# Two-layer transformer trunk with memory attention, gating and feed-forward blocks

A Trainium2 kernel in raw Bass, and a series of changes to it. Each change is traced through the code, then its result is given.

SP streams the weights in units of two halves through the four slots of `raw`. For each half ScalarE writes a float32r copy into `w_hi`, and the residual `raw - w_hi` goes into `w_lo`; VectorE forms it, except for the halves chosen by `on_pool`, which GpSimd takes. The tensor engine multiplies hi and lo parts of activations and weights into three PSUM accumulators, three products per pair of tiles, and counts each finished half on `half_used`. Ordering between engines is by explicit semaphores, among them `raw_loaded` for the loads, `hi_ready`, `lo_ready` and `pool_lo` for the split, and `half_used` to release the four slots of `w_hi` and `w_lo`.

## The inputs

The reference program's inputs, by name, type and shape:

~~~text
x: float32 [1, 256, 2048]
mem: float32 [1, 256, 2048]
norm_mix: float32 [2, 2048]
w_in: float32 [2, 2048, 9216]
gate_b: float32 [2, 3, 2048]
sgu_norm: float32 [2, 128]
sgu_w: float32 [2, 4, 128, 128]
sgu_b: float32 [2, 4, 128]
q_norm: float32 [2, 128]
k_norm: float32 [2, 128]
mem_norm: float32 [2, 2048]
w_mem_kv: float32 [2, 2048, 1024]
mq_norm: float32 [2, 128]
mk_norm: float32 [2, 128]
w_br_sgu: float32 [2, 512, 2048]
w_br_attn: float32 [2, 1024, 2048]
w_br_mem: float32 [2, 512, 2048]
w_out: float32 [2, 2048, 2048]
norm_ffn: float32 [2, 2048]
w_gate_up: float32 [2, 2048, 11264]
w_down: float32 [2, 5632, 2048]
~~~

## The kernel

This version passes the check below. Parts that the changes do not touch are left out, as marked.

~~~python
from contextlib import ExitStack
import numpy as np
import concourse.bass as bass
from concourse import mybir
F32 = mybir.dt.float32
F32R = mybir.dt.float32r
I32 = mybir.dt.int32
ALU = mybir.AluOpType
ACT = mybir.ActivationFunctionType
AX_X = mybir.AxisListType.X
P = 128
DEPTH = 2
D = 2048
SEQ = 256
TB = SEQ // P
HD = 128
N_Q, N_KV, N_MEM = 8, 2, 4
GROUP = N_Q // N_KV
N_HEADS = N_MEM + N_Q
SGU_G = 4
D_FF = 5632
N_BRANCH = 3
EPS = 1e-6
GRID_W = 64
ROPE_THETA = 10000.0
SCALE = float(HD) ** -0.5
COLS = 512
KT = D // P
UNIT_KT = 4
HALF_KT = 2
UNIT = UNIT_KT * COLS
HALF = HALF_KT * COLS
NC = D // COLS
FULL = KT // HALF_KT
RAW_SLOTS = 4
DMA_RING = 2048
SPLIT_SLOTS = 4
ACT_GROUPS = D_FF // COLS
PART = 4
LAST = ACT_GROUPS - 2 * PART
SQ = 32
QUADS = P // SQ
MEMROW_UNIT, XT_UNIT, X_UNIT = RAW_SLOTS + 2, RAW_SLOTS + 3, 3 * RAW_SLOTS
TR_Y0 = 6 + NC
U_AT, U_OUT = 18, 38
MEM_V_KT, KV_V_KT = 10, 14
PARTS = ((0, PART), (PART, PART), (2 * PART, LAST))
EARLY = NC - 1
X_ACC = (0, 1, 2, 0)
WARM_UP = 5
SEED = float(0x5F3759DF)
def units_of(w, chunk):
    k = w.shape[0] // (UNIT_KT * P)
    return (w[:, chunk * COLS:(chunk + 1) * COLS].reshape(k, UNIT_KT, P, COLS)
            .transpose(0, 2, 1, 3).reshape(k, P, UNIT))
# ... lines 56 to 81 left out
N_UNITS = (2 * KT + 6 * KT + 3 * NC * KT + NC * (4 + 4 + 8) + NC * KT + 2 * ACT_GROUPS * KT
           + NC * D_FF // P) // UNIT_KT
MEM_UNIT = N_UNITS - 3 * NC * PART
FFN_ORDER = [("a", 0)]
# ... lines 86 to 89 left out
FFN_ACC = {name: (2, 0, 1)[i % 3] for i, name in enumerate(FFN_ORDER)}
LAST_ACC = FFN_ACC[len(PARTS) - 1, NC - 1]
V_MEM, V_MIX, V_FFN, V_MQ, V_MK, V_SGUB = 0, KT, 2 * KT, 3 * KT, 3 * KT + 1, 3 * KT + 2
N_VEC = V_SGUB + SGU_G
HEADS_AT = 8 * FULL
POOL_FROM, POOL_TO = HEADS_AT + (NC + 1 + 9) * FULL, HEADS_AT + (NC + 1 + 9 + 2 + NC) * FULL + 12
BIAS_FREE = [HEADS_AT + FULL * c + 4 for c in range(1, NC + 1)]
for c_ in range(NC - 1):
    BIAS_FREE += [HEADS_AT + FULL * (5 + 3 * c_) + 4, HEADS_AT + FULL * (5 + 3 * c_) + 11]
def on_pool(h):
    r = h % (2 * N_UNITS)
    return r % 4 == 0 and POOL_FROM <= r < POOL_TO
POOL_HALVES = [h for h in range(DEPTH * 2 * N_UNITS) if on_pool(h)]
def pool_before(h):
    return sum(1 for p_ in POOL_HALVES if p_ < h)
class Counts:
    def __init__(self):
        self.n = {}
    def add(self, name, k=1):
        self.n[name] = self.n.get(name, 0) + k
    def at(self, name, more=0, times=1):
        return self.n.get(name, 0) * times + more
def trunk(nc, weights, x_in, xT_in, mem_in, memT_in, vecs_in, gains_in, sguT_in, rope_in, bias_in, out):
    with ExitStack() as ctx:
        def sb(name, shape, dt=F32):
            return ctx.enter_context(nc.sbuf_tensor(name, shape, dt))
        def psum(name, shape):
            return ctx.enter_context(nc.psum_tensor(name, shape, F32))
        def sem(name):
            return ctx.enter_context(nc.semaphore(name))
        raw = sb("raw", [P, RAW_SLOTS, UNIT])
        w_hi = sb("w_hi", [P, SPLIT_SLOTS, HALF], F32R)
        w_lo = sb("w_lo", [P, SPLIT_SLOTS, HALF], F32R)
        a_hi = sb("a_hi", [P, KT, SEQ], F32R)
        a_lo = sb("a_lo", [P, KT, SEQ], F32R)
        b_hi = sb("b_hi", [P, KT, SEQ], F32R)
        b_lo = sb("b_lo", [P, KT, SEQ], F32R)
        x = sb("x", [P, TB, D])
        y = sb("y", [P, TB * D])
        rows = sb("rows", [P, 6, TB, COLS])
        mem_v = sb("mem_v", [P, TB, COLS])
        mem_kT = sb("mem_kT", [P, N_MEM, SEQ])
        mem_qT = sb("mem_qT", [P, N_MEM, SEQ])
        kT = sb("kT", [P, N_KV, SEQ])
        qT = sb("qT", [P, N_Q, SEQ])
        prob_b = sb("prob_b", [P, TB, SEQ])
        rope = sb("rope", [P, 2, TB, HD])
        turns = sb("turn", [P, 4, TB, HD])
        vecs_all = sb("vecs_all", [P, DEPTH, N_VEC])
        ident = sb("ident", [P, P])
        bias = sb("bias", [P, 2, COLS])
        stats = sb("stats", [P, 192])
        R_U, R_V, R_KV, R_MQ, R_Q = 0, 1, 2, 3, 4
        R_MK, R_TMP = R_Q, R_Q + 1
        y_rows = y[:, :].rearrange("p (t n) -> p t n", t=TB)
        xT = x[:, :, :].rearrange("p t d -> p (t d)").rearrange("p (k s) -> p k s", k=KT)
        memT = y[:, :].rearrange("p (k s) -> p k s", k=KT)
        mem_rows = rows[:, 0:4, :, :].rearrange("p a t n -> p (a t n)").rearrange("p (t n) -> p t n", t=TB)
        uT = rows[:, R_V, :, :].rearrange("p t n -> p (t n)").rearrange("p (k s) -> p k s", k=SGU_G)
        yT = [rows[:, r, :, :].rearrange("p t n -> p (t n)").rearrange("p (k s) -> p k s", k=4)
              for r in (R_MQ, R_KV, R_Q, R_TMP)]
        v_rows = rows[:, R_KV, :, N_KV * HD:COLS]
        sguT = qT[:, 0:2, :].rearrange("p a b -> p (a b)")
        gains = qT[:, 2:4, :].rearrange("p a b -> p (a b)")[:, 0:3 * HD]
        rs_mem, rs_x, rs_ffn = stats[:, 0:2], stats[:, 2:4], stats[:, 4:6]
        ss_mem, ss_x, ss_sum = stats[:, 6:8], stats[:, 8:10], stats[:, 10:12]
        ss_ffn = stats[:, 12:20].rearrange("p (t c) -> p t c", t=TB)
        ss, rs, newton, guess = stats[:, 20:28], stats[:, 28:36], stats[:, 140:164], stats[:, 164:188]
        kv_ss, q_ss = stats[:, 112:116], stats[:, 116:140]
        q_scale = stats[:, 52:76].rearrange("p (g t h) -> p g t h", g=3, t=TB)
        top = stats[:, 76:80].rearrange("p (b t) -> p b t", t=TB)
        low = stats[:, 80:84].rearrange("p (b t) -> p b t", t=TB)
        den = stats[:, 84:88].rearrange("p (b t) -> p b t", t=TB)
        inv = stats[:, 88:92].rearrange("p (b t) -> p b t", t=TB)
        roles = [((a_hi, a_lo), (b_hi, b_lo)), ((b_hi, b_lo), (a_hi, a_lo))]
        acc = [psum(f"acc{i}", [P, TB, COLS]) for i in range(3)]
        tr = psum("tr", [P, 4, SEQ])
        scores = acc[2]
        pT_ps = tr[:, 0:2, :]
        oT_ps = tr[:, 2:4, :]
        raw_loaded = [sem(f"raw_loaded{s}") for s in range(RAW_SLOTS)]
        hi_ready, lo_ready, half_used = sem("hi_ready"), sem("lo_ready"), sem("half_used")
        pool_lo = sem("pool_lo")
        taken = [sem(f"taken{i}") for i in range(3)]
        tr_done, tr_free = sem("tr_done"), sem("tr_free")
        op_hi = sem("op_hi")
        heads_turned, u_turned = sem("heads_turned"), sem("u_turned")
        mem_ready, head_ready = sem("mem_ready"), sem("head_ready")
        rows_ready = sem("rows_ready")
        sig_ready = sem("sig_ready")
        sgu_done, sums_done, rs_ready = sem("sgu_done"), sem("sums_done"), sem("rs_ready")
        mem_loaded = [sem(f"mem_loaded{s}") for s in range(FULL)]
        second_loaded = [sem(f"second_loaded{s}") for s in range(RAW_SLOTS)]
        quarter_loaded, first_hi, first_ready = sem("quarter_loaded"), sem("first_hi"), sem("first_ready")
        first_op = sem("first_op")
        tail_ready = sem("tail_ready")
        y_turned, y_ready = sem("y_turned"), sem("y_ready")
        xT_loaded, h_ready = sem("xT_loaded"), sem("h_ready")
        x_loaded, memrow_loaded = sem("x_loaded"), sem("memrow_loaded")
        vecs_loaded, rope_loaded, layer_loaded = sem("vecs_loaded"), sem("rope_loaded"), sem("layer_loaded")
        bias_loaded, bias_used = [sem("bias_loaded0"), sem("bias_loaded1")], sem("bias_used")
        ident_ready = sem("ident_ready")
        scored, low_ready, exp_done = sem("scored"), sem("low_ready"), sem("exp_done")
        inv_ready, prob_ready = sem("inv_ready"), sem("prob_ready")
        pT_done, pT_hi, pT_ready, oT_done = sem("pT_done"), sem("pT_hi"), sem("pT_ready"), sem("oT_done")
        v_hi_ready, v_ready, u_ready = sem("v_hi_ready"), sem("v_ready"), sem("u_ready")
        stored, x_final = sem("stored"), sem("x_final")
        load_step = sem("load_step")
        def prob(a):
            return rows[:, R_Q, :, 0:SEQ] if a % 2 == 0 else prob_b[:, :, :]
        def probT(m, a):
            return m[:, TB * (a % 2):TB * (a % 2) + TB, :]
        def value_kt(a):
            return MEM_V_KT + a if a < N_MEM else KV_V_KT + (a - N_MEM) // GROUP
        def by_token(m, kt0, heads):
            return m[:, kt0:kt0 + heads, :].rearrange("p h (t d) -> p t h d", t=TB)
        def by_value_head(v):
            return v.rearrange("p t (h d) -> p t h d", d=HD)
        def head_kt(a):
            return SGU_G + a
        def columns(c):
            return slice(c * COLS, (c + 1) * COLS) if isinstance(c, int) else bass.ds(c * COLS, COLS)
        def kts(j):
            return slice(4 * j, 4 * j + 4) if isinstance(j, int) else bass.ds(j * 4, 4)
        block = ctx.enter_context(nc.Block())
        @block.sync
        def _(sp):
            stream = weights.rearrange("l u p n -> (l u) p n")
            def load_memory(s):
                kt = slice(s * HALF_KT, (s + 1) * HALF_KT)
                sp.dma_start(memT[:, kt, :], memT_in[:, kt, :]).then_inc(mem_loaded[s], 16)
            def load_unit(u):
                s = u % RAW_SLOTS
                freed = 2 * (u - RAW_SLOTS) + 2
                sp.wait_ge(lo_ready, freed - pool_before(freed))
                if on_pool(freed - 2):
                    sp.wait_ge(pool_lo, pool_before(freed))
                sp.dma_start(raw[:, s, :], stream[u]).then_inc(raw_loaded[s], 16)
            sp.dma_start(raw[:, 0, 0:COLS], stream[0, :, 0:COLS]).then_inc(raw_loaded[0], 16)
            sp.dma_start(raw[:, 0, COLS:HALF], stream[0, :, COLS:HALF]).then_inc(quarter_loaded, 16)
            for s in range(RAW_SLOTS):
                if s > 0:
                    sp.dma_start(raw[:, s, 0:HALF], stream[s, :, 0:HALF]).then_inc(raw_loaded[s], 16)
                    load_memory(2 * s)
                sp.dma_start(raw[:, s, HALF:], stream[s, :, HALF:]).then_inc(second_loaded[s], 16)
                if s > 0:
                    load_memory(2 * s + 1)
            for u in range(RAW_SLOTS, DEPTH * N_UNITS):
                if u == MEMROW_UNIT:
                    sp.dma_start(mem_rows, mem_in.rearrange("b (t p) d -> p (b t) d", p=P)).then_inc(memrow_loaded, 16)
                if u == XT_UNIT:
                    sp.dma_start(xT, xT_in).then_inc(xT_loaded, 16)
                if u == X_UNIT:
                    sp.wait_ge(h_ready, NC)
                    sp.dma_start(x[:, :, :], x_in.rearrange("b (t p) d -> p (b t) d", p=P)).then_inc(x_loaded, 16)
                if u == MEM_UNIT:
                    sp.wait_ge(tr_done, TR_Y0)
                    for s in range(FULL):
                        load_memory(s)
                load_unit(u)
            out_rows = out.rearrange("b (t p) d -> p (b t) d", p=P)
            for c in range(NC - 1):
                sp.wait_ge(x_final, c + 1)
                sp.dma_start(out_rows[:, :, columns(c)], x[:, :, columns(c)]).then_inc(stored, 16)
            sp.wait_ge(x_final, NC)
            sp.dma_start(out_rows[:, 0, columns(NC - 1)], x[:, 0, columns(NC - 1)]).then_inc(stored, 16)
            sp.wait_ge(x_final, NC + 1)
            sp.dma_start(out_rows[:, 1, D - COLS:D - COLS // 2], x[:, 1, D - COLS:D - COLS // 2]).then_inc(stored, 16)
            sp.wait_ge(stored, 16 * (NC - 1 + TB + 1))
        @block.gpsimd
        def _(pool):
            n = Counts()
            pool.memset(prob_b[:, :, :], 0.0).then_inc(ident_ready, 1)
            pool.memset(ident[:, :], 0.0).then_inc(ident_ready, 1)
            pool.wait_ge(ident_ready, 2)
            pool.affine_select(out=ident[:, :], in_=ident[:, :], compare_op=ALU.not_equal, fill=1.0,
                               base=0, pattern=[[-1, P]], channel_multiplier=1).then_inc(ident_ready, 1)
            def load_bias(k, layer):
                pool.wait_ge(bias_used, n.at("bias", 1))
                pool.sem_inc(load_step, 1)
                pool.dma_start(bias[:, k % 2, :], bias_in[layer, k:k + 1, :].to_broadcast([P, COLS])
                               ).then_inc(bias_loaded[k % 2], 16)
                n.add("bias")
            def scale_head(a):
                pool.wait_ge(inv_ready, n.at("head", 1))
                pool.tensor_tensor(prob(a), prob(a), inv[:, a % 2, :].unsqueeze(2).to_broadcast([P, TB, SEQ]),
                                   ALU.mult).then_inc(prob_ready, 1)
                n.add("head")
            def split_to(position):
                while n.n.get("half", 0) < position:
                    h = n.n.get("half", 0)
                    if on_pool(h):
                        pool.wait_ge(hi_ready, h + 1)
                        pool.tensor_tensor(w_lo[:, h % SPLIT_SLOTS, :],
                                           raw[:, h // 2 % RAW_SLOTS, h % 2 * HALF:(h % 2 + 1) * HALF],
                                           w_hi[:, h % SPLIT_SLOTS, :].bitcast(F32), ALU.subtract
                                           ).then_inc(pool_lo, 1)
                    n.add("half")
            pool.wait_ge(half_used, FULL)
            pool.sem_inc(load_step, 1)
            pool.dma_start(rope[:, :, :, :], rope_in).then_inc(rope_loaded, 16)
            for layer in range(DEPTH):
                pool.wait_ge(scored, n.at("head", 1))
                pool.sem_inc(load_step, 1)
                pool.dma_start(sguT, sguT_in[layer]).then_inc(layer_loaded, 16)
                pool.dma_start(gains, gains_in[layer].to_broadcast([P, 3 * HD])).then_inc(layer_loaded, 16)
                load_bias(0, layer)
                load_bias(1, layer)
                at = layer * 2 * N_UNITS
                for a in range(N_HEADS):
                    split_to(at + HEADS_AT + 2 * a + 10)
                    scale_head(a)
                    if a in (3, 7, 11):
                        load_bias(2 + a // 4, layer)
                for k in range(5, N_BRANCH * NC):
                    split_to(at + BIAS_FREE[k - 2] + 1)
                    load_bias(k, layer)
                split_to(at + 2 * N_UNITS)
        @block.tensor
        def _(pe):
            n = Counts()
            def half(acc_i, hi, lo, kt, first, last):
                at = n.at("half")
                slot = at % SPLIT_SLOTS
                for k in range(HALF_KT):
                    if at == 0 and k == 0:
                        pe.wait_ge(first_op, 1)
                        pe.wait_ge(first_ready, 1)
                    elif k == 0 and on_pool(at):
                        pe.wait_ge(pool_lo, pool_before(at + 1))
                    elif k == 0 or at == 0:
                        pe.wait_ge(lo_ready, at + 1 - pool_before(at + 1))
                    if at == 0 and k == 1:
                        pe.wait_ge(mem_ready, 1)
                    wh = w_hi[:, slot, k * COLS:(k + 1) * COLS]
                    wl = w_lo[:, slot, k * COLS:(k + 1) * COLS]
                    for t in range(TB):
                        o = acc[acc_i][:, t, :]
                        tok = slice(t * P, (t + 1) * P)
                        pe.matmul(o, hi[:, kt + k, tok], wh, start=first and k == 0, stop=False)
                        pe.matmul(o, hi[:, kt + k, tok], wl, start=False, stop=False)
                        mm = pe.matmul(o, lo[:, kt + k, tok], wh, start=False, stop=last and k == HALF_KT - 1)
                mm.then_inc(half_used, 1)
                n.add("half")
            def last_pair(acc_i, hi, lo, kt):
                at = n.at("half")
                for t in range(TB):
                    o = acc[acc_i][:, t, :]
                    tok = slice(t * P, (t + 1) * P)
                    for h in range(2):
                        if t == 0:
                            pe.wait_ge(lo_ready, at + h + 1 - pool_before(at + h + 1))
                        for k in range(HALF_KT):
                            wh = w_hi[:, (at + h) % SPLIT_SLOTS, columns(k)]
                            wl = w_lo[:, (at + h) % SPLIT_SLOTS, columns(k)]
                            row = kt + h * HALF_KT + k
                            pe.matmul(o, hi[:, row, tok], wh, start=False, stop=False)
                            pe.matmul(o, hi[:, row, tok], wl, start=False, stop=False)
                            mm = pe.matmul(o, lo[:, row, tok], wh, start=False, stop=h == 1 and k == HALF_KT - 1)
                    if t == 0:
                        mm.then_inc(tail_ready, 1)
                mm.then_inc(half_used, 2)
                n.add("half", 2)
            def chunk(acc_i, hi, lo, halves=FULL, kt=0, first=0, upto=None, need=()):
                if first == 0:
                    pe.wait_ge(taken[acc_i], n.at(f"acc{acc_i}", 1))
                    n.add(f"acc{acc_i}")
                for h in range(first, halves if upto is None else upto):
                    if h in need:
                        pe.wait_ge(tr_free, n.at("tr", 1 - need[h]))
                    half(acc_i, hi, lo, kt + h * HALF_KT, h == 0, h == halves - 1)
            def transposes(src, blocks=4):
                pe.wait_ge(tr_free, n.at("tr", 1))
                for b in range(blocks):
                    for t in range(TB):
                        tp = pe.transpose(tr[:, b, t * P:(t + 1) * P], src(b, t), ident[:, :])
                tp.then_inc(tr_done, 1)
                n.add("tr")
            def rows_at(r):
                return lambda b, t: rows[:, r, t, b * HD:(b + 1) * HD]
            def x_at(c):
                return lambda b, t: x[:, t, c * COLS + b * P:c * COLS + (b + 1) * P]
            def y_at(c):
                return lambda b, t: y_rows[:, t, c * COLS + b * P:c * COLS + (b + 1) * P]
            def wait_rows():
                n.add("rows")
                pe.wait_ge(rows_ready, n.at("rows"))
            def wait_taken(acc_i):
                pe.wait_ge(taken[acc_i], n.at(f"acc{acc_i}", 1))
            def head_scores(a):
                if a >= 2:
                    pe.wait_ge(exp_done, n.at("head", -1))
                for t in range(TB):
                    tok = slice(t * P, (t + 1) * P)
                    if a < N_MEM:
                        q_, k_ = mem_qT[:, a, tok], mem_kT[:, a, :]
                    else:
                        q_, k_ = qT[:, a - N_MEM, tok], kT[:, (a - N_MEM) // GROUP, :]
# ... lines 388 to 390 left out
            def head_turn(a):
                pe.wait_ge(prob_ready, n.at("turned", 1))
                if a == 0:
                    pe.wait_ge(tr_free, n.at("tr", 1))
                else:
                    pe.wait_ge(pT_ready, n.at("turned"))
# ... lines 397 to 422 left out
            for layer in range(DEPTH):
                A, B = roles[layer]
# ... lines 425 to 429 left out
                if layer > 0:
                    n.add("tr", 2)
                for h in range(FULL):
                    chunk(1, *B, first=h, upto=h + 1)
# ... lines 434 to 442 left out
                chunk(1, *A)
                n.add("tr")
                chunk(0, *A, upto=6)
                wait_rows()
# ... lines 447 to 483 left out
                def y_wait(c):
                    pe.wait_ge(y_ready, NC * layer + c + 1)
# ... lines 486 to 492 left out
                for c in range(2, NC):
                    chunk(X_ACC[c], *B)
                n.add("tr", NC)
                first, second = FFN_ACC["a", 0], FFN_ACC["b", 0]
                chunk(first, *A, upto=2 * EARLY, need={0: 3, 2: 2, 4: 1})
# ... lines 498 to 500 left out
                for p, (j0, groups) in enumerate(PARTS):
                    for j in range(j0, j0 + groups):
                        if j > 0:
                            chunk(FFN_ACC["b", j], *A)
                        n.add("tr")
                        if j + 1 < ACT_GROUPS:
                            chunk(FFN_ACC["a", j + 1], *A)
# ... lines 508 to 512 left out
                    else:
# ... lines 514 to 518 left out
                        for c in range(2, NC):
                            if layer < DEPTH - 1 or c < NC - 1:
                                chunk(acc_of[c], *B, halves=halves)
                            else:
                                chunk(acc_of[c], *B, halves=halves, upto=halves - 2)
                                last_pair(acc_of[c], *B, (halves - 2) * HALF_KT)
        @block.scalar
        def _(act):
            n = Counts()
            act.dma_start(vecs_all[:, :, :], vecs_in).then_inc(vecs_loaded, 16)
            for s in range(2):
                kt = slice(s * HALF_KT, (s + 1) * HALF_KT)
                act.dma_start(memT[:, kt, :], memT_in[:, kt, :]).then_inc(mem_loaded[s], 16)
            def split(halves):
                for _ in range(halves):
                    h = n.n.get("half", 0)
                    slot, part = h // 2 % RAW_SLOTS, h % 2
                    if part == 0:
                        act.wait_ge(raw_loaded[slot], 16 * (h // (2 * RAW_SLOTS) + 1))
                    elif h < 2 * RAW_SLOTS:
                        act.wait_ge(second_loaded[slot], 16)
                    if h >= SPLIT_SLOTS:
                        act.wait_ge(half_used, h - SPLIT_SLOTS + 1)
                    act.activation(w_hi[:, h % SPLIT_SLOTS, :], raw[:, slot, part * HALF:(part + 1) * HALF],
                                   ACT.Copy).then_inc(hi_ready, 1)
                    n.add("half")
            def chunk_done(lead):
                act.wait_ge(half_used, n.at("half", -lead))
            def wait_tr():
                n.add("tr")
                act.wait_ge(tr_done, n.at("tr"))
            def op_gain(hi, kt0, gain):
                wait_tr()
                for k in range(kt0, kt0 + 4):
                    last = act.activation(hi[:, k, :], tr[:, k - kt0, :], ACT.Copy,
                                          scale=vecs_all[:, layer, gain + k:gain + k + 1])
                last.then_inc(op_hi, 1)
            def op_first(kt0):
                for k in range(kt0, kt0 + 4):
                    last = act.activation(a_hi[:, k, :], xT[:, k, :], ACT.Copy,
                                          scale=vecs_all[:, 0, V_MIX + k:V_MIX + k + 1])
                last.then_inc(op_hi, 1)
            def op_mem(of, s):
                act.wait_ge(mem_loaded[s], 16 * (of + 1))
                for kt in range(s * HALF_KT, (s + 1) * HALF_KT):
                    last = act.activation(roles[of][1][0][:, kt, :], memT[:, kt, :], ACT.Copy,
                                          scale=vecs_all[:, of, V_MEM + kt:V_MEM + kt + 1])
                last.then_inc(op_hi, 1)
            def op_plain(hi):
                wait_tr()
                act.activation(hi, tr[:, :, :], ACT.Copy).then_inc(op_hi, 1)
            def turn_out(dst, scale=1.0, blocks=4):
                wait_tr()
                act.activation(dst, tr[:, 0:blocks, :], ACT.Copy, scale=scale).then_inc(tr_free, 1)
            def take_out(acc_i, r, func, sums=None, spare=None):
                chunk_done(4)
                if sums is not None:
                    heads = sums.shape[1] // TB
                    for t in range(TB):
                        for g in range(heads):
                            act.activation(rows[:, spare, t, g * HD:(g + 1) * HD],
                                           acc[acc_i][:, t, g * HD:(g + 1) * HD], ACT.Square,
                                           scale=rs_x[:, t:t + 1], accum_out=sums[:, t * heads + g:t * heads + g + 1])
                for t in range(TB):
                    last = act.activation(rows[:, r, t, :], acc[acc_i][:, t, :], func, scale=rs_x[:, t:t + 1])
                last.then_inc(taken[acc_i], 1)
                n.add(f"acc{acc_i}")
            def wait_taken(acc_i):
                n.add(f"acc{acc_i}")
                act.wait_ge(taken[acc_i], n.at(f"acc{acc_i}", 1))
            def head_exp(a):
# ... lines 590 to 592 left out
                for t in range(TB):
                    last = act.activation(prob(a)[:, t, :], scores[:, a % 2, t * SEQ:(t + 1) * SEQ], ACT.Exp,
                                          bias=low[:, a % 2, t:t + 1],
                                          scale=q_scale[:, a // 4, t, a % 4:a % 4 + 1],
                                          accum_out=den[:, a % 2, t:t + 1])
                last.then_inc(exp_done, 1)
                n.add("head")
            def head_pT(a):
                act.wait_ge(pT_done, n.at("pT", 1))
                if a >= 2:
                    act.wait_ge(oT_done, n.at("pT", -1))
                act.activation(probT(m_hi, a), pT_ps, ACT.Copy).then_inc(pT_hi, 1)
                n.add("pT")
            def head_out(a):
                act.wait_ge(oT_done, n.at("oT", 1))
                act.activation(m_hi[:, head_kt(a), :], oT_ps[:, a % 2, :], ACT.Copy).then_inc(op_hi, 1)
                n.add("oT")
            def row_sums(src, t, out_):
                return act.activation(mem_rows[:, t, :], src[:, t, :], ACT.Square, accum_out=out_[:, t:t + 1])
            for layer in range(DEPTH):
                (h_hi, h_lo), (m_hi, m_lo) = roles[layer]
                if layer == 0:
                    act.wait_ge(ident_ready, 1)
                    act.activation(stats[:, 110:111], prob_b[:, 0, 0:1], ACT.Copy)
                    act.wait_ge(raw_loaded[0], 16)
                    act.activation(w_hi[:, 0, 0:COLS], raw[:, 0, 0:COLS], ACT.Copy).then_inc(first_hi, 1)
                    act.wait_ge(vecs_loaded, 16)
                    act.wait_ge(mem_loaded[0], 16)
                    for kt in range(HALF_KT):
                        act.activation(b_hi[:, kt, :], memT[:, kt, :], ACT.Copy,
                                       scale=vecs_all[:, 0, V_MEM + kt:V_MEM + kt + 1]).then_inc(op_hi, 1)
                    act.wait_ge(quarter_loaded, 16)
                    act.activation(w_hi[:, 0, COLS:HALF], raw[:, 0, COLS:HALF], ACT.Copy).then_inc(hi_ready, 1)
                    n.add("half")
                    for s in range(1, FULL):
# ... lines 628 to 672 left out
                split(2)
                turn_out(mem_kT[:, :, :], vecs_all[:, layer, V_MK:V_MK + 1])
                split(2)
                take_out(1, R_V, ACT.Gelu)
                act.activation(by_token(m_hi, MEM_V_KT, N_MEM), by_value_head(mem_v[:, :, :]), ACT.Copy
                               ).then_inc(v_hi_ready, 1)
                split(4)
                split(4)
                take_out(0, R_KV, ACT.Copy, kv_ss, R_TMP)
                split(8)
                take_out(1, R_MQ, ACT.Copy, q_ss[:, 0:8], R_Q)
                split(8)
                take_out(0, R_Q, ACT.Copy, q_ss[:, 8:16], R_TMP)
                split(4)
                for s in range((NC + 1) * FULL):
                    split(1)
                    if s == 3:
                        take_out(1, R_Q + 1, ACT.Copy, q_ss[:, 16:24], R_V)
                    if s == 11:
                        act.activation(by_token(m_hi, KV_V_KT, N_KV), by_value_head(v_rows), ACT.Copy
                                       ).then_inc(v_hi_ready, 1)
                    if s % 2 == 0 and 0 <= (s - 8) // 2 < N_HEADS:
# ... lines 695 to 699 left out
                    if s == U_OUT:
                        act.wait_ge(u_turned, n.at("layer", 1))
                        act.activation(m_hi[:, 0:SGU_G, :], uT, ACT.Copy
                                       ).then_inc(op_hi, 1)
                n.add("acc0", NC // 2)
# ... lines 705 to 721 left out
                def op_y(c):
                    act.wait_ge(y_turned, NC * layer + c + 1)
                    act.activation(m_hi[:, 4 * c:4 * c + 4, :], yT[c], ACT.Copy).then_inc(op_hi, 1)
                split(2)
                op_y(0)
# ... lines 727 to 732 left out
                def x_sums(c):
                    wait_taken(X_ACC[c])
                    for t in range(TB):
                        last = act.activation(rows[:, R_Q, t, :], x[:, t, columns(c)], ACT.Square,
                                              accum_out=ss_ffn[:, t, c:c + 1])
                    last.then_inc(sums_done, 1)
# ... lines 739 to 754 left out
                def sigmoid_inner(j, ahead=4, behind=4):
                    split(ahead)
                    chunk_done(4)
                    for t in range(TB):
                        last = act.activation(rows[:, R_U, t, :], acc[FFN_ACC["a", j]][:, t, :], ACT.Sigmoid,
                                              scale=rs_ffn[:, t:t + 1])
                    last.then_inc(sig_ready, 1)
                    split(behind)
# ... lines 763 to 791 left out
        def _(dve):
# ... lines 793 to 796 left out
            def split(halves):
                for _ in range(halves):
                    h = n.n.get("half", 0)
                    slot, part = h // 2 % RAW_SLOTS, h % 2
                    dve.wait_ge(hi_ready, n.at("half", 1))
                    if not on_pool(h):
                        dve.tensor_tensor(w_lo[:, h % SPLIT_SLOTS, :], raw[:, slot, part * HALF:(part + 1) * HALF],
# ... lines 804 to 806 left out
            def chunk_done(lead=4):
                dve.wait_ge(half_used, n.at("half", -lead))
            def wait_hi():
                n.add("op")
                dve.wait_ge(op_hi, n.at("op"))
            def op_gain(hi, lo, kt0, gain):
                wait_hi()
                for k in range(kt0, kt0 + 4):
                    last = dve.scalar_tensor_tensor(out=lo[:, k, :], in0=tr[:, k - kt0, :],
                                                    scalar=vecs_all[:, layer, gain + k:gain + k + 1],
                                                    in1=hi[:, k, :].bitcast(F32), op0=ALU.mult, op1=ALU.subtract)
                last.then_inc(tr_free, 1)
            def op_first(kt0):
                wait_hi()
                for k in range(kt0, kt0 + 4):
                    last = dve.scalar_tensor_tensor(out=a_lo[:, k, :], in0=xT[:, k, :],
                                                    scalar=vecs_all[:, 0, V_MIX + k:V_MIX + k + 1],
                                                    in1=a_hi[:, k, :].bitcast(F32), op0=ALU.mult, op1=ALU.subtract)
                last.then_inc(h_ready, 1)
            def op_mem(of, s):
                wait_hi()
                hi, lo = roles[of][1]
                for kt in range(s * HALF_KT, (s + 1) * HALF_KT):
                    last = dve.scalar_tensor_tensor(out=lo[:, kt, :], in0=memT[:, kt, :],
                                                    scalar=vecs_all[:, of, V_MEM + kt:V_MEM + kt + 1],
                                                    in1=hi[:, kt, :].bitcast(F32), op0=ALU.mult, op1=ALU.subtract)
                last.then_inc(mem_ready, 1)
            def rows_of(r):
                return rows[:, r, :, :]
            def x_of(c):
                return x[:, :, columns(c)]
            def turn_heads(dst, of, part):
                for pq in range(QUADS):
                    src = of[pq * SQ:(pq + 1) * SQ, :, :].rearrange("p t (k f i) -> p t k f i", f=QUADS, i=SQ)
                    to = dst[part * SQ:(part + 1) * SQ, :, :].rearrange("p k (t q i) -> p t k q i", t=TB, q=QUADS)
                    last = dve.transpose(to[:, :, :, pq, :], src[:, :, :, part, :])
                return last
            def turn(of, part):
                if part == 0:
                    dve.drain()
                    dve.wait_ge(tr_free, n.at("tr", 1))
                    n.add("tr")
                for pq in range(QUADS):
# ... lines 850 to 854 left out
            def op_plain(kt):
                wait_hi()
                dve.tensor_tensor(m_lo[:, kt, :], tr[:, :, :], m_hi[:, kt, :].bitcast(F32), ALU.subtract
                                  ).then_inc(tr_free, 1)
# ... lines 859 to 877 left out
            def by_head(r, heads=4):
                return rows[:, r, :, 0:heads * HD].rearrange("p t (h d) -> p t h d", h=heads)
            def head_sums(r, tmp, heads=4):
                dve.tensor_tensor(by_head(tmp, heads), by_head(r, heads), by_head(r, heads), ALU.mult)
                dve.drain()
                dve.tensor_reduce(ss[:, 0:TB * heads].rearrange("p (t h) -> p t h", h=heads), by_head(tmp, heads),
                                  AX_X, ALU.add)
                dve.drain()
            def head_norm(r, heads=4):
                by = rs[:, 0:TB * heads].rearrange("p (t h) -> p t h", h=heads).unsqueeze(3)
                return dve.tensor_tensor(by_head(r, heads), by_head(r, heads),
                                         by.to_broadcast([P, TB, heads, HD]), ALU.mult)
# ... lines 890 to 921 left out
            def take_scaled(acc_i, dst, factor):
                chunk_done()
                for t in range(TB):
                    last = dve.tensor_scalar(dst[:, t, :], acc[acc_i][:, t, :], factor[:, t:t + 1], None, ALU.mult)
                last.then_inc(taken[acc_i], 1)
                n.add(f"acc{acc_i}")
# ... lines 928 to 938 left out
            def take_x(acc_i, c):
                xc = x[:, :, columns(c)]
                last = dve.tensor_tensor(xc, acc[acc_i][:, :, :], xc, ALU.add)
                n.add(f"acc{acc_i}")
                return last
            def wait_taken(acc_i):
                n.add(f"acc{acc_i}")
                dve.wait_ge(taken[acc_i], n.at(f"acc{acc_i}", 1))
# ... lines 947 to 955 left out
            def head_lo(a):
                dve.wait_ge(pT_hi, n.at("pT", 1))
                dve.tensor_tensor(probT(m_lo, a), pT_ps, probT(m_hi, a).bitcast(F32), ALU.subtract
                                  ).then_inc(pT_ready, 1)
                n.add("pT")
            def values_lo(kt0, heads, src):
                n.add("v")
                dve.wait_ge(v_hi_ready, n.at("v"))
                dve.tensor_tensor(by_token(m_lo, kt0, heads), by_value_head(src),
                                  by_token(m_hi, kt0, heads).bitcast(F32), ALU.subtract).then_inc(v_ready, 1)
            def head_inv(a):
                dve.wait_ge(exp_done, n.at("inv", 1))
                dve.reciprocal(inv[:, a % 2, :], den[:, a % 2, :]).then_inc(inv_ready, 1)
                n.add("inv")
            def head_out(a):
                wait_hi()
                dve.tensor_tensor(m_lo[:, head_kt(a), :], oT_ps[:, a % 2, :], m_hi[:, head_kt(a), :].bitcast(F32),
                                  ALU.subtract).then_inc(head_ready, 1)
            def turn_tables():
                dve.wait_ge(rope_loaded, 16)
# ... lines 976 to 986 left out
            for layer in range(DEPTH):
                (h_hi, h_lo), (m_hi, m_lo) = roles[layer]
                if layer == 0:
                    dve.wait_ge(first_hi, 1)
                    dve.tensor_tensor(w_lo[:, 0, 0:COLS], raw[:, 0, 0:COLS], w_hi[:, 0, 0:COLS].bitcast(F32),
                                      ALU.subtract).then_inc(first_ready, 1)
                    dve.wait_ge(vecs_loaded, 16)
                    for kt, done in ((0, first_op), (1, mem_ready)):
                        wait_hi()
                        dve.scalar_tensor_tensor(out=b_lo[:, kt, :], in0=memT[:, kt, :],
                                                 scalar=vecs_all[:, 0, V_MEM + kt:V_MEM + kt + 1],
                                                 in1=b_hi[:, kt, :].bitcast(F32), op0=ALU.mult,
                                                 op1=ALU.subtract).then_inc(done, 1)
                    dve.wait_ge(hi_ready, 1)
                    dve.tensor_tensor(w_lo[:, 0, COLS:HALF], raw[:, 0, COLS:HALF], w_hi[:, 0, COLS:HALF].bitcast(F32),
                                      ALU.subtract).then_inc(lo_ready, 1)
                    n.add("half")
                    for s in range(1, FULL):
# ... lines 1005 to 1176 left out
                def wait_sig():
                    n.add("sig")
                    dve.wait_ge(sig_ready, n.at("sig"))
                def turn_y(c, part):
                    last = turn_heads(yT[c], y_rows[:, :, columns(c)], part)
                    if part == QUADS - 1:
                        last.then_inc(y_turned, 1)
                def op_y(c):
                    wait_hi()
                    dve.tensor_tensor(m_lo[:, 4 * c:4 * c + 4, :], yT[c], m_hi[:, 4 * c:4 * c + 4, :].bitcast(F32),
                                      ALU.subtract).then_inc(y_ready, 1)
                def gates(c):
                    yc = y_rows[:, :, columns(c)]
# ... lines 1190 to 1200 left out
                def branch(acc_i, r, c):
                    yc = y_rows[:, :, columns(c)]
                    dve.tensor_tensor(rows[:, r, :, :], rows[:, r, :, :], acc[acc_i][:, :, :], ALU.mult
                                      ).then_inc(taken[acc_i], 1)
                    n.add(f"acc{acc_i}")
                    dve.drain()
                    return dve.tensor_tensor(yc, yc, rows[:, r, :, :], ALU.add)
# ... lines 1208 to 1264 left out
                def take_inner(acc_i, r):
                    for t in range(TB):
                        last = dve.scalar_tensor_tensor(out=rows[:, r, t, :], in0=acc[acc_i][:, t, :],
                                                        scalar=rs_ffn[:, t:t + 1], in1=rows[:, R_U, t, :],
                                                        op0=ALU.mult, op1=ALU.mult)
                    last.then_inc(taken[acc_i], 1)
                    n.add(f"acc{acc_i}")
                def gate_inner(j, ahead=5, behind=3):
                    split(ahead)
                    wait_sig()
                    take_inner(FFN_ACC["a", j], R_U)
                    split(behind)
                def add_x(p, c, before, after):
                    split(before)
                    chunk_done()
                    i = FFN_ACC[p, c]
                    take_x(i, c).then_inc(taken[i], 1)
                    if layer == DEPTH - 1 and p == len(PARTS) - 1:
                        dve.drain().then_inc(x_final, 1)
                    split(after)
# ... lines 1285 to 1334 left out
def kernel(x, mem, norm_mix, w_in, gate_b, sgu_norm, sgu_w, sgu_b, q_norm, k_norm, mem_norm, w_mem_kv,
# ... lines 1336 to 1338 left out
    def per_feature(v):
        return np.asarray(v).reshape(-1, P).T
# ... lines 1341 to 1369 left out
    args = [nc.dram_tensor(name, a.shape, F32, kind="ExternalInput").ap() for name, a in arrays.items()]
    out = nc.dram_tensor("out", tuple(np.shape(x)), F32, kind="ExternalOutput").ap()
# ... lines 1372 to 1375 left out
~~~

## The check

Each version is built for the chip and then run in the instruction-level simulator with its race detector on. The run must end, and the outputs must be finite and agree with the reference within bounds. A version can fail by a data race (a PSUM bank conflict among them), a semaphore race, a deadlock, NaN or inf, wrong values, a read of memory that it has not written, or a refusal by the build. The simulator fills memory that was never written with NaN and refuses most reads of bytes that still belong to an earlier tile.

## Change 1, to the kernel above

~~~diff
--- before.py
+++ after.py
@@ -169,7 +169,7 @@
         oT_ps = tr[:, 2:4, :]
         raw_loaded = [sem(f"raw_loaded{s}") for s in range(RAW_SLOTS)]
         hi_ready, lo_ready, half_used = sem("hi_ready"), sem("lo_ready"), sem("half_used")
-        pool_lo = sem("pool_lo")
+        neg_ready, pool_lo = sem("neg_ready"), sem("pool_lo")
         taken = [sem(f"taken{i}") for i in range(3)]
         tr_done, tr_free = sem("tr_done"), sem("tr_free")
         op_hi = sem("op_hi")
@@ -223,7 +223,7 @@
                 freed = 2 * (u - RAW_SLOTS) + 2
                 sp.wait_ge(lo_ready, freed - pool_before(freed))
                 if on_pool(freed - 2):
-                    sp.wait_ge(pool_lo, pool_before(freed))
+                    sp.wait_ge(neg_ready, pool_before(freed))
                 sp.dma_start(raw[:, s, :], stream[u]).then_inc(raw_loaded[s], 16)
             sp.dma_start(raw[:, 0, 0:COLS], stream[0, :, 0:COLS]).then_inc(raw_loaded[0], 16)
             sp.dma_start(raw[:, 0, COLS:HALF], stream[0, :, COLS:HALF]).then_inc(quarter_loaded, 16)
@@ -259,6 +259,7 @@
         @block.gpsimd
         def _(pool):
             n = Counts()
+            weight_rows = weights.rearrange("l u p n -> (l u) p n")
             pool.memset(prob_b[:, :, :], 0.0).then_inc(ident_ready, 1)
             pool.memset(ident[:, :], 0.0).then_inc(ident_ready, 1)
             pool.wait_ge(ident_ready, 2)
@@ -279,11 +280,10 @@
                 while n.n.get("half", 0) < position:
                     h = n.n.get("half", 0)
                     if on_pool(h):
-                        pool.wait_ge(hi_ready, h + 1)
-                        pool.tensor_tensor(w_lo[:, h % SPLIT_SLOTS, :],
-                                           raw[:, h // 2 % RAW_SLOTS, h % 2 * HALF:(h % 2 + 1) * HALF],
-                                           w_hi[:, h % SPLIT_SLOTS, :].bitcast(F32), ALU.subtract
-                                           ).then_inc(pool_lo, 1)
+                        pool.wait_ge(neg_ready, pool_before(h + 1))
+                        pool.dma_start(w_lo[:, h % SPLIT_SLOTS, :],
+                                       weight_rows[h // 2, :, h % 2 * HALF:(h % 2 + 1) * HALF],
+                                       accum_op=ALU.add).then_inc(pool_lo, 16)
                     n.add("half")
             pool.wait_ge(half_used, FULL)
             pool.sem_inc(load_step, 1)
@@ -316,7 +316,7 @@
                         pe.wait_ge(first_op, 1)
                         pe.wait_ge(first_ready, 1)
                     elif k == 0 and on_pool(at):
-                        pe.wait_ge(pool_lo, pool_before(at + 1))
+                        pe.wait_ge(pool_lo, 16 * pool_before(at + 1))
                     elif k == 0 or at == 0:
                         pe.wait_ge(lo_ready, at + 1 - pool_before(at + 1))
                     if at == 0 and k == 1:
@@ -541,6 +541,9 @@
                         act.wait_ge(half_used, h - SPLIT_SLOTS + 1)
                     act.activation(w_hi[:, h % SPLIT_SLOTS, :], raw[:, slot, part * HALF:(part + 1) * HALF],
                                    ACT.Copy).then_inc(hi_ready, 1)
+                    if on_pool(h):
+                        act.activation(w_lo[:, h % SPLIT_SLOTS, :], raw[:, slot, part * HALF:(part + 1) * HALF],
+                                       ACT.Copy, scale=-1.0).then_inc(neg_ready, 1)
                     n.add("half")
             def chunk_done(lead):
                 act.wait_ge(half_used, n.at("half", -lead))
~~~

For halves where `on_pool(h)` holds, ScalarE now writes the negated raw half into `w_lo` and GpSimd adds the weights onto it by an accumulating DMA, replacing GpSimd's subtraction. Two things are to be checked: whether `neg_ready` orders every read of a `raw` slot before SP reloads it, and whether `16 * pool_before(at + 1)` on `pool_lo` means that half's DMA into `w_lo` has fully landed.

`POOL_FROM` is 176, `POOL_TO` is 236, and `on_pool` picks every fourth half, always the first of its unit. For such a half only ScalarE reads `raw`: once for `w_hi`, then for `w_lo` with `.then_inc(neg_ready, 1)`. GpSimd's source is now `weight_rows`, and VectorE skips the half. Before unit 92 reloads slot 0, `freed` is 178 and SP awaits `neg_ready` at 1. The Trainium skill's PSUM page calls ScalarE's queue strict FIFO, so that count stands behind both copies. The unchanged `lo_ready` wait covers half 177.

`pool_lo` rises by 16 per DMA; PE awaits 16 at half 176 and 32 at half 180. The skill's DMA page warns that two DMAs in flight on one semaphore can fill each other's count. Half 180's DMA needs `neg_ready` at 2, which ScalarE raises only after `half_used` 177, and PE gives that only after seeing 16.

So one such DMA is in flight at a time, and each total means its data has landed. Its sum is weight minus rounded weight, the old residual, and the chain through `neg_ready` also puts the `w_hi` copy before PE's reads.

Verdict: it passes the check.

Result: the version passed the check.

## Change 2, on top of change 1

~~~diff
--- before.py
+++ after.py
@@ -223,7 +223,7 @@
                 freed = 2 * (u - RAW_SLOTS) + 2
                 sp.wait_ge(lo_ready, freed - pool_before(freed))
                 if on_pool(freed - 2):
-                    sp.wait_ge(neg_ready, pool_before(freed))
+                    sp.wait_ge(hi_ready, freed - 1)
                 sp.dma_start(raw[:, s, :], stream[u]).then_inc(raw_loaded[s], 16)
             sp.dma_start(raw[:, 0, 0:COLS], stream[0, :, 0:COLS]).then_inc(raw_loaded[0], 16)
             sp.dma_start(raw[:, 0, COLS:HALF], stream[0, :, COLS:HALF]).then_inc(quarter_loaded, 16)
@@ -539,11 +539,11 @@
                         act.wait_ge(second_loaded[slot], 16)
                     if h >= SPLIT_SLOTS:
                         act.wait_ge(half_used, h - SPLIT_SLOTS + 1)
-                    act.activation(w_hi[:, h % SPLIT_SLOTS, :], raw[:, slot, part * HALF:(part + 1) * HALF],
-                                   ACT.Copy).then_inc(hi_ready, 1)
                     if on_pool(h):
                         act.activation(w_lo[:, h % SPLIT_SLOTS, :], raw[:, slot, part * HALF:(part + 1) * HALF],
                                        ACT.Copy, scale=-1.0).then_inc(neg_ready, 1)
+                    act.activation(w_hi[:, h % SPLIT_SLOTS, :], raw[:, slot, part * HALF:(part + 1) * HALF],
+                                   ACT.Copy).then_inc(hi_ready, 1)
                     n.add("half")
             def chunk_done(lead):
                 act.wait_ge(half_used, n.at("half", -lead))
~~~

In ScalarE's `split` the negated copy into `w_lo` now precedes the copy into `w_hi`, and `load_unit` waits on `hi_ready` instead of `neg_ready`. Two things are to be checked: whether SP's wait for `freed - 1` on `hi_ready` covers both copies' reads of `raw`, and whether the tensor engine's wait on `pool_lo` places its reads of `w_hi` after that half's `w_hi` copy.

ScalarE raises `hi_ready` once per half, so it stands at 177 after the `w_hi` copy of half 176. For unit 92 `freed` is 178, and SP awaits exactly 177. The negated copy of half 176 now comes earlier in the same queue, which the Trainium skill's PSUM page calls strict FIFO. Both reads of the first half of `raw` slot 0 are therefore covered by SP's wait, and `lo_ready` covers the second half. The reload is ordered.

At half 176 the negated copy raises `neg_ready` to 1. GpSimd awaits only that, starts its DMA, and the DMA brings `pool_lo` to 16. In `half`, PE takes the branch `elif k == 0 and on_pool(at)` and awaits `pool_lo` at 16 and nothing from `hi_ready`. This chain ends at the negated copy, while the `w_hi` copy is the next ScalarE instruction.

PE's preceding `lo_ready` wait, at 176 for half 175, leads back through VectorE's `hi_ready` wait to the `w_hi` copy of half 175 only. Nothing places the write of `w_hi` slot 0 for half 176 before the matmul that reads `wh`: a data race on `w_hi`.

Verdict: it fails with a data race.

Result: the version failed with a data race.

~~~text
RaceCondition: Single-core race (core 0)
READ(w_hi) without proper synchronization with prior op WRITE(w_hi) which is Activation instruction #320, but this READ is only synchronized with Activation instructions through #319.
Prior Instruction I-15299 : ACT Activation out=[dt.float32r@w_hi_set:[[4096, 128], [1, 1024]]] in=[dt.float32@raw_set:[[8192, 128], [1, 1024]], 0, 1, 0] func=ActivationFunctionType.Copy  update:S[hi_ready]++1
Current Instruction I-3842 :  PE Matmult wait:S[pool_lo]>=16 out=[dt.float32@acc1_set:[[1024, 128], [1, 512]]] in=[dt.float32r@w_hi_set:[[4096, 128], [1, 512]], dt.float32r@a_hi_set:[[4096, 128], [1, 128]]] start_tensor_calc=True stop_tensor_calc=False tile_size=(128, 128) tile_position=(0, 0) 
~~~

## Change 3, to the kernel above

~~~diff
--- before.py
+++ after.py
@@ -223,7 +223,7 @@
                 freed = 2 * (u - RAW_SLOTS) + 2
                 sp.wait_ge(lo_ready, freed - pool_before(freed))
                 if on_pool(freed - 2):
-                    sp.wait_ge(pool_lo, pool_before(freed))
+                    sp.wait_ge(hi_ready, freed - 1)
                 sp.dma_start(raw[:, s, :], stream[u]).then_inc(raw_loaded[s], 16)
             sp.dma_start(raw[:, 0, 0:COLS], stream[0, :, 0:COLS]).then_inc(raw_loaded[0], 16)
             sp.dma_start(raw[:, 0, COLS:HALF], stream[0, :, COLS:HALF]).then_inc(quarter_loaded, 16)
~~~

In `load_unit`, the wait that precedes reloading a slot whose first half belongs to GpSimd is now on `hi_ready` at `freed - 1` instead of on `pool_lo`. Two things are to be checked: whether ScalarE can raise `hi_ready` to `freed - 1` without the unit this load brings, and whether GpSimd's subtraction in `split_to` has finished reading the `raw` slot before the DMA overwrites it.

The first load affected is unit 92, with `freed` at 178, going into slot 0 over unit 88, which holds halves 176 and 177. SP now awaits `hi_ready` at 177. ScalarE raises it with the `w_hi` copy of half 176, which needs unit 88, loaded long before, and `half_used` at 173. Neither depends on unit 92, so this wait closes no circle.

Half 176 belongs to GpSimd. Its `pool.tensor_tensor` in `split_to` waits for `hi_ready` at 177 and then reads `raw` slot 0, columns 0 to 1023, signalling the end of that read only on `pool_lo`. SP's new wait is satisfied by the same increment that lets the subtraction begin, so it does not order the two.

The other wait, `lo_ready` at 178 - 1 = 177, counts VectorE's halves through 177 without 176. VectorE's `split` awaits only `hi_ready` and skips GpSimd's half, so no order comes from there. `pool_lo` no longer guards the reload anywhere in `load_unit`. The DMA's write of `raw` slot 0 is unordered against GpSimd's read of it: a data race.

Verdict: it fails with a data race.

Result: the version failed with a data race.

~~~text
RaceCondition: Single-core race (core 0)
WRITE(raw) without proper synchronization with prior op READ(raw) which is Pool instruction #36, but this WRITE is only synchronized with Pool instructions through #27. The current op is SDMA packets on HWDGE queue of SP (qSPDynamicHW) engines 0,1,2,3,4,5,6,7,8,9,10,11,12,13,14,15 (#106 on engine 0).
Prior Instruction I-1165 :  PL TensorTensor wait:S[hi_ready]>=177 out=[dt.float32r@w_lo_set:[[4096, 128], [1, 1024]]] in=[dt.float32@raw_set:[[8192, 128], [1, 1024]], dt.float32@w_hi_set:[[4096, 128], [1, 1024]]] op=AluOpType.subtract  update:S[pool_lo]++1
[cut]
~~~
